# A change to a kernel

A Trainium2 kernel in Tile for eight cores. Each change is traced through the code before it is run; then its result is given, and at the end why.

## The inputs

From the reference program:

~~~python
D_MODEL = 1024
BATCH = 1
SEQ = 2048
DEPTH = 1
CHUNK = 64
Q_BLOCK = 128
EPS = 1e-6
SB_HEADS = 8
SB_HEAD_DIM = 64
SB_WIDTH = SB_HEADS * SB_HEAD_DIM
MLA_HEADS = 8
MLA_NOPE_DIM = 64
MLA_ROPE_DIM = 32
MLA_V_DIM = 64
MLA_Q_LORA = 384
MLA_KV_LORA = 256
MLA_QK_DIM = MLA_NOPE_DIM + MLA_ROPE_DIM
MLA_WIDTH = MLA_HEADS * MLA_V_DIM
ROPE_THETA = 10000.0
N_BRANCH = 2
IN_SPLIT_SIZES = (SB_WIDTH, SB_WIDTH, SB_WIDTH, SB_WIDTH,
                  MLA_Q_LORA, MLA_KV_LORA, MLA_ROPE_DIM, MLA_WIDTH,
                  N_BRANCH * D_MODEL)
IN_COLS = sum(IN_SPLIT_SIZES)
kernel_name = "hybrid_stickbreaking_mla_gated_block"
_drawn_inputs = setup_float32
def setup_float32(seed: int = 0) -> dict:
    key = jax.random.key(0)
    ks = jax.random.split(key, 16)
    f32 = jnp.float32
    def nrm(k, shape, fan_in):
        return jax.random.normal(k, shape, f32) * (fan_in ** -0.5)
    def gain(k, n):
        return 1.0 + 0.01 * jax.random.normal(k, (DEPTH, n), f32)
    return {
        "x": jax.random.normal(ks[0], (BATCH, SEQ, D_MODEL), f32),
        "norm_in_g": gain(ks[1], D_MODEL),
        "w_in": nrm(ks[2], (DEPTH, D_MODEL, IN_COLS), D_MODEL),
        "b_gate": 0.1 * jax.random.normal(ks[3], (DEPTH, N_BRANCH * D_MODEL), f32),
        "q_norm_g": gain(ks[4], MLA_Q_LORA),
        "w_q_up": nrm(ks[5], (DEPTH, MLA_Q_LORA, MLA_HEADS * MLA_QK_DIM), MLA_Q_LORA),
        "kv_norm_g": gain(ks[6], MLA_KV_LORA),
        "w_kv_up": nrm(ks[7], (DEPTH, MLA_KV_LORA, MLA_HEADS * (MLA_NOPE_DIM + MLA_V_DIM)), MLA_KV_LORA),
        "w_o_sb": nrm(ks[8], (DEPTH, SB_WIDTH, D_MODEL), SB_WIDTH),
        "w_o_mla": nrm(ks[9], (DEPTH, MLA_WIDTH, D_MODEL), MLA_WIDTH),
        "w_out": nrm(ks[10], (DEPTH, D_MODEL, D_MODEL), D_MODEL),
        "norm_f_g": 1.0 + 0.01 * jax.random.normal(ks[11], (D_MODEL,), f32),
    }
def setup_float32(seed=0):
    import zlib
    import numpy as np
    out = dict(_drawn_inputs(seed))
    spreads = {}
    factors = {'norm_in_g': 8.0, 'b_gate': 7.292, 'q_norm_g': 8.0, 'kv_norm_g': 8.0, 'norm_f_g': 5.653}
    for name, (base, spread) in spreads.items():
        noise = np.random.default_rng([zlib.crc32(name.encode()), seed]).standard_normal(out[name].shape)
        drawn = base * np.exp(spread * noise) if base else spread * noise
        out[name] = __import__('jax').numpy.asarray(drawn.astype(out[name].dtype))
    for name, factor in factors.items():
        out[name] = (out[name] * factor).astype(out[name].dtype)
    return out
def setup_inputs():
    return {k: jnp.asarray(v).astype(jnp.bfloat16) for k, v in setup_float32(0).items()}
~~~

## The kernel

This version passes the check below. Parts that the changes do not touch are left out, as marked.

~~~python
import numpy as np
import ml_dtypes
import concourse.bass as bass
from concourse import mybir
F32 = mybir.dt.float32
BF = mybir.dt.bfloat16
HF = mybir.dt.float16
ALU = mybir.AluOpType
AF = mybir.ActivationFunctionType
AX = mybir.AxisListType
GROUPS = [list(range(8))]
EPS = 1e-6
# ... lines 13 to 15 left out
def _rope_table():
    half = 16
# ... lines 18 to 23 left out
        for hh in range(4):
# ... lines 25 to 43 left out
    c[127, 1216:1344] = 1.0
    c[:, 768:896] = NEG
    c[64:128, 896:960] = NEG
    return c.astype(ml_dtypes.bfloat16)
def kernel(tc, ins, outs):
    nc = tc.nc
    out = outs[0]
    x = ins["x"]
# ... lines 52 to 60 stand in the diff
                    incs.append(cc.remote_dma_broadcast_einops(o, i, remote_sem=s, rearrange="R p S f -> S p R f"))
                else:
                    incs.append(cc.remote_dma_broadcast_einops(o, i, remote_sem=s, repeat="R p f -> S p R f"))
            for (o, i, kind), s, n in zip(pairs, cc.sems, incs):
                cc.wait_inc(s, n, acquire=[o])
    def after(ins_, dep):
        tc.add_manual_dep(ins_.ins, dep.ins.name, mybir.DependencyInfo(mybir.DependencyClass.Sync, mybir.DependencyReason.DATA), reason="queue order of the loads")
    ps = tc.psum_pool(name="ps", bufs=1)
    P = tc.sbuf_pool(name="pers", bufs=1)
    man = tc.manual_schedule(engines={ET.PE, ET.Activation, ET.DVE, ET.SP, ET.Pool})
    with ps as ps, P as P, man:
        def zt(name="z"):
            return ps.tile([128, 1024], F32, name=name, tag="z", bufs=3)
        def split(z, a):
            return z[:].rearrange("p (a b) -> p a b", a=a)
        cst = P.tile([128, 1344], BF, name="cst")
        ident = cst[:, 0:128]
        tri1 = cst[:, 256:384]
        tri2 = cst[:, 128:384]
        mask_m1 = cst[:, 384:448]
# ... lines 81 to 85 left out
        last = cst[:, 1216:1344]
        identh = P.tile([128, 128], HF, name="identh")
        zeros = P.tile([128, 1], F32, name="zeros")
        nhalf = P.tile([128, 1], F32, name="nhalf")
        x_sb = P.tile([128, 2, 1024], BF, name="x_sb")
        xT = P.tile([128, 8, 256], HF, name="xT")
        vecT = P.tile([128, 32], F32, name="vecT")
        gfb = P.tile([128, 1024], BF, name="gfb")
# ... lines 94 to 97 left out
        nM = P.tile([97, 2, 2048], HF, name="nM")
        vaug = P.tile([128, 16, 65], HF, name="vaug")
        gsig = P.tile([128, 16, 256], HF, name="gsig")
        silug = P.tile([128, 8, 256], HF, name="silug")
        wgr = P.tile([128, 8, 8, 2, 64], BF, name="wgr", tag="wgr", bufs=1)
# ... lines 103 to 110 left out
        L = {3: P.tile([128, 16, 512], HF, name="L3", tag="L3", bufs=1)}
        def qcols(tile, lo, hi, Q, c0):
            return tile[lo:hi, Q * 512 + c0:(Q + 1) * 512]
        def soft(Q, pr):
            c0 = 256 if pr == 2 * Q + 1 else 0
            diag = pr >= 2 * Q
            z = zt("zs")
            for i, (kk, qq, lo) in enumerate(((nKQ, nQK, 0), (nQK, nKQ, 64))):
                kt = 2 * pr + i
                nc.tensor.matmul(z[:, i * 512 + c0:(i + 1) * 512], kk[lo:lo + 64, kt * 128:(kt + 1) * 128], qcols(qq, lo, lo + 64, Q, c0), start=True, stop=not diag)
            if diag:
                nc.tensor.matmul(z[:, c0:c0 + 128], ident, tri1, start=False, stop=True)
                nc.tensor.matmul(z[:, 512 + c0:768 + c0], ident, tri2, start=False, stop=True)
            nc.scalar.activation(L[Q][:, 2 * pr:2 * pr + 2, c0:512], split(z, 2)[:, :, c0:512], AF.Softplus)
        soft_list = [(Q, pr) for Q in (3, 2, 1, 0) for pr in range(2 * Q + 1, -1, -1)]
        def softs(n):
            for _ in range(n):
# ... lines 128 to 144 stand in the diff
                carry[Q, kt] = None
            elif kt == nk - 2:
                carry[Q, kt] = (Lq[:, nk - 1, 256:512], 256)
            else:
                s = P.tile([128, 512], HF, name="s", tag="s", bufs=14)
                if kt == nk - 3:
                    nc.vector.memset(s[:, 0:256], 0.0)
                    nc.vector.tensor_tensor(s[:, 256:512], Lq[:, nk - 1, 256:512], Lq[:, nk - 2, 256:512], ALU.add)
                else:
                    nc.vector.tensor_tensor(s[:], carry[Q, kt + 1][0], Lq[:, kt + 1, :], ALU.add)
                carry[Q, kt] = (s[:], 0)
        order = [(Q, kt) for Q in (3, 2, 1, 0) for kt in range(4 * Q + 3, -1, -1)]
        done = [0]
        def soft_ready(Q, kt):
            return all((Q, pr) not in soft_list for pr in range((kt + 1) // 2, 2 * Q + 2))
        def more(n, lim):
            for _ in range(n):
# ... lines 162 to 173 stand in the diff
            wc = S.tile([128, 8, 672], BF, name="wc", tag="wc", bufs=1)
# ... lines 175 to 189 stand in the diff
            nc.sync.dma_start(out=wc[:], in_=win_v[:, :, 2048:2720])
            nc.sync.dma_start(out=wqu[:], in_=ins["w_q_up"][0].rearrange("(k p) c -> p k c", p=128))
            nc.sync.dma_start(out=wkvu[:], in_=ins["w_kv_up"][0].rearrange("(k p) c -> p k c", p=128))
            nc.sync.dma_start(out=wv[:], in_=win_v[:, :, 1024:1536])
# ... lines 194 to 204 stand in the diff
                nc.vector.tensor_scalar(st[:, 2 + t:3 + t], st[:, t:t + 1], 1.0 / 1024, EPS, ALU.mult, ALU.add)
                nc.scalar.activation(st[:, 2 + t:3 + t], st[:, 2 + t:3 + t], AF.Abs_reciprocal_sqrt)
                nc.vector.tensor_scalar(dg[:, t, :], identh[:], st[:, 2 + t:3 + t], None, ALU.mult)
                hp = zt("hp")
                hps.append(hp)
                for k in range(8):
                    nc.tensor.matmul(hp[:, k * 128:(k + 1) * 128], x_sb[:, t, k * 128:(k + 1) * 128], dg[:, t, :], start=True, stop=True)
            for t in range(2):
                ts_ = slice(t * 128, (t + 1) * 128)
# ... lines 214 to 224 stand in the diff
                for e in range(2):
                    nc.scalar.mul(dv[:, 0:2, e, :], zz[e * 64:e * 64 + 64, 0:2], scale)
                for e in range(2):
                    last = nc.vector.tensor_scalar_mul(dv[:, 2:4, e, :], zz[e * 64:e * 64 + 64, 2:4], scale)
                return last
            sQK = S.tile([128, 8, 256], HF, name="sQK")
            for i in range(2):
                z = zt()
                for e in range(4):
                    c0 = (i * 4 + e) * 128
                    for k in range(8):
                        nc.tensor.matmul(z[:, e * 256:(e + 1) * 256], wqk[:, k, c0:c0 + 128], xT[:, k, :], start=(k == 0), stop=(k == 7))
                qk_done = heads(z, sQK[i * 64:(i + 1) * 64], slice(0, 256), 0.125 if i == 0 else 1.0)
            rQK = S.tile([128, 8, 256], HF, name="rQK")
            rKQ = S.tile([128, 8, 256], HF, name="rKQ")
            a2a([(rQK[:], sQK[:], "a2a"), (rKQ[0:64], sQK[64:128], "a2a"), (rKQ[64:128], sQK[0:64], "a2a")])
            wg = S.tile([128, 8, 1024], BF, name="wg", tag="wqk", bufs=1)
            for i in range(2):
                d = nc.sync.dma_start(out=wg[:, :, i * 512:(i + 1) * 512], in_=win_v[:, :, (1536, 2720)[i]:(2048, 3232)[i]])
# ... lines 244 to 249 stand in the diff
            nc.vector.tensor_copy(wkr[:, :, 48:64], wc[:, :, 640:656])
            wqr = S.tile([128, 3, 2, 8, 32], BF, name="wqr")
            wqu_v = wqu[:].rearrange("p k (h e) -> p k h e", e=96)
            wqn = S.tile([128, 3, 8, 64], BF, name="wqn")
            wkn = S.tile([128, 2, 8, 64], BF, name="wkn")
            wkv_v = wkvu[:].rearrange("p k (h e) -> p k h e", e=128)
            for j in range(3):
# ... lines 257 to 266 left out
            for j in (0, 1, 2, 5, 3, 4):
                for k in range(8):
                    lw = wkr[:, k, :] if j == 5 else wc[:, k, j * 128:(j + 1) * 128]
                    nc.tensor.matmul(dsts[j], lw, xT[:, k, :], start=(k == 0), stop=(k == 7))
                if j == 2:
                    nc.scalar.activation(sq[:, 0:3, :], latA[:, 0:768].rearrange("p (a b) -> p a b", a=3), AF.Square)
            nc.scalar.activation(sq[:, 3:5, :], latB[:, 0:512].rearrange("p (a b) -> p a b", a=2), AF.Square)
            sM = S.tile([96, 8, 512], HF, name="sM", tag="sM", bufs=1)
            kt1 = S.tile([32, 256], F32, name="kt1")
            kt2 = S.tile([32, 256], F32, name="kt2")
            nc.vector.tensor_tensor(kt1[:], latA[0:32, 768:1024], rope[0:32, 0, :], ALU.mult)
            nc.vector.tensor_tensor(kt2[:], latA[32:64, 768:1024], rope[32:64, 1, :], ALU.mult)
# ... lines 279 to 290 stand in the diff
                    nc.tensor.matmul(zv[t][:], xT[:, k, t * 128:(t + 1) * 128], wv[:, k, :], start=(k == 0), stop=(k == 7))
                if t == 0:
                    for b, js in ((0, (0, 1, 2)), (1, (3, 4))):
                        for i, j in enumerate(js):
                            nc.tensor.matmul(latB[:, 512 + b * 256:768 + b * 256], ones[:], sq[:, j, :], start=(i == 0), stop=(i == len(js) - 1))
            cn = S.tile([128, 5, 256], HF, name="cn")
            inv = S.tile([128, 2, 256], F32, name="inv")
            nc.vector.tensor_scalar(inv[:, 0, :], latB[:, 512:768], 384.0 * EPS, None, ALU.add)
            nc.vector.tensor_scalar(inv[:, 1, :], latB[:, 768:1024], 256.0 * EPS, None, ALU.add)
            nc.scalar.activation(inv[:], inv[:], AF.Abs_reciprocal_sqrt)
            for j in range(5):
# ... lines 302 to 310 stand in the diff
                    for j in range(3):
                        o = (v * 2 + q4) * 256
                        nc.tensor.matmul(z[:, o:o + 256], wqr[:, j, v, q4 * 4:q4 * 4 + 4, :], cn[:, j, :], start=(j == 0), stop=(j == 2))
            r1 = S.tile([128, 2, 256], F32, name="r1")
            r2 = S.tile([128, 2, 256], F32, name="r2")
            zz = split(z, 4)
# ... lines 317 to 373 stand in the diff
            def gate_tanh(i):
                if i >= 4:
                    sl = silug[:, (i - 4) * 4:(i - 3) * 4, :]
                    th = S.tile([128, 4, 256], HF, name="th", tag="th", bufs=1)
                    nc.scalar.activation(th[:], sl, AF.Tanh, scale=0.5)
                    nc.vector.scalar_tensor_tensor(sl, th[:], 1.0, sl, ALU.add, ALU.mult)
                else:
                    sl = gsig[:, i * 4:i * 4 + 4, :]
                    nc.scalar.activation(sl, sl, AF.Tanh, scale=0.5)
# ... lines 383 to 392 left out
            def sb_z(Q, pr):
                c0 = 256 if pr == 2 * Q + 1 else 0
                z = zt("zb")
                for i in (1, 0):
                    kt = 2 * pr + i
                    b = i * 512
                    ca = carry[Q, kt]
                    nc.tensor.matmul(z[:, b + c0:b + 512], negU, L[Q][:, kt, c0:512], start=True, stop=ca is None)
                    if ca is not None:
                        nc.tensor.matmul(z[:, b + ca[1]:b + 512], negI, ca[0], start=False, stop=True)
                w = S.tile([128, 2, 512], HF, name="w", tag="w", bufs=3)
                nc.scalar.activation(w[:, :, c0:512], split(z, 2)[:, :, c0:512], AF.Exp)
                return w
            def sb_pv(Q, pr, w):
                if Q not in pvs:
                    pvs[Q] = ps.tile([128, 512], F32, name="pvs", tag="pvs", bufs=1)[:, 0:256].rearrange("p (a b) -> p a b", a=4)
                for i in (1, 0):
                    kt = 2 * pr + i
                    for j in range(max(0, kt - 4 * Q), 4):
                        nc.tensor.matmul(pvs[Q][:, j, :], w[:, i, j * 128:(j + 1) * 128], dV[:, kt, :], start=(kt == 4 * Q + 3 and j == 3), stop=False)
                        if kt == 0:
                            jt = 4 * Q + j
                            nc.tensor.matmul(pvs[Q][:, j, :], last, vN[:, jt, :], start=False, stop=(j == 3))
            def mla_z(Q, pr):
                c0 = 256 if pr == 2 * Q + 1 else 0
                diag = pr >= 2 * Q
                z = zt("zm")
                for i in range(2):
                    kt = 2 * pr + i
                    b = i * 512
                    t2 = kt // 8
                    nc.tensor.matmul(z[:, b + c0:b + 512], nM[:, 1, kt * 128:(kt + 1) * 128], nM[:, 0, Q * 512 + c0:(Q + 1) * 512], start=True, stop=not diag)
                    if diag:
                        o = b + c0
                        m = cst[:, 768:960] if i else mask_m2
                        nc.tensor.matmul(z[:, o:o + 64 + 128 * i], ident, m, start=False, stop=True)
                p = S.tile([128, 2, 512], BF, name="p", tag="p", bufs=3)
                nc.scalar.activation(p[:, :, c0:512], split(z, 2)[:, :, c0:512], AF.Exp)
                return p
            def mla_pv(Q, pr, p):
                if Q not in pvm:
                    pvm[Q] = ps.tile([128, 512], F32, name="pvm", tag="pvm", bufs=1)[:, 0:260].rearrange("p (a b) -> p a b", a=4)
                for i in range(2):
                    kt = 2 * pr + i
# ... lines 437 to 597 stand in the diff
~~~

## The check

Each version is built for the chip and then run in the instruction-level simulator with its race detector on. The run must end, and the outputs must be finite and agree with the reference within bounds. A version can fail by a data race, a semaphore race, a deadlock, NaN or inf, wrong values, a read of memory that it has not written, or a refusal by the build. The simulator fills memory that was never written with NaN and refuses most reads of bytes that still belong to an earlier tile. Tile gives a tile its slot at its first write; tiles of one tag take their slots in the order in which the code first writes them, while other ready work may be reordered; a deadlock over slots is found when the kernel is built.

## Change 1, to the kernel above

~~~diff
--- before.py
+++ after.py
@@ -52,9 +52,9 @@
     w_in = ins["w_in"]
     pid = nc.sync.partition_id()
     ET = mybir.EngineType
-    def a2a(pairs):
+    def a2a(pairs, stream=None):
         outs_ = [o for o, _, _ in pairs]
-        with tc.collective(replica_groups=GROUPS, shared_outs=outs_, sems=len(pairs)) as cc:
+        with tc.collective(replica_groups=GROUPS, shared_outs=outs_, sems=len(pairs), stream=stream) as cc:
             incs = []
             for (o, i, kind), s in zip(pairs, cc.sems):
                 if kind == "a2a":
@@ -128,17 +128,16 @@
                 soft(*soft_list.pop(0))
         carry = {}
         def gate(i):
-            z = zt("zg")
-            for e in range(4):
+            def unit(e):
+                z = zt("zg")
                 for k in range(8):
                     lw = wgr[:, k, (i - 4) * 4 + e, :, :] if i >= 4 else wgl[i // 2][:, k, ((i % 2) * 4 + e) * 128:((i % 2) * 4 + e + 1) * 128]
-                    nc.tensor.matmul(z[:, e * 256:(e + 1) * 256], lw, xT[:, k, :], start=(k == 0), stop=(k == 7))
-                yield
-            if i >= 4:
-                nc.vector.tensor_copy(silug[:, (i - 4) * 4:(i - 3) * 4, :], split(z, 4))
-            else:
-                nc.vector.tensor_tensor(gsig[:, i * 4:i * 4 + 4, :], split(z, 4), vecT[:, 8 + i * 4:12 + i * 4].unsqueeze(2).to_broadcast([128, 4, 256]), ALU.add)
-            yield
+                    nc.tensor.matmul(z[:, 0:256], lw, xT[:, k, :], start=(k == 0), stop=(k == 7))
+                if i >= 4:
+                    nc.vector.tensor_copy(silug[:, (i - 4) * 4 + e, :], z[:, 0:256])
+                else:
+                    nc.vector.tensor_scalar(gsig[:, i * 4 + e, :], z[:, 0:256], vecT[:, 8 + i * 4 + e:9 + i * 4 + e], None, ALU.add)
+            return [lambda e=e: unit(e) for e in range(4)]
         def sums(Q, kt):
             Lq, nk = L[Q], 4 * Q + 4
             if kt == nk - 1:
@@ -162,12 +161,13 @@
                 if done[0] < min(lim, len(order)) and soft_ready(*order[done[0]]):
                     sums(*order[done[0]])
                     done[0] += 1
-        def step(g, n=1):
-            for _ in range(n):
-                next(g, None)
-        def drain(g):
-            for _ in g:
-                pass
+        def mix(u, v):
+            keyed = [((i + 0.5) / len(l), j, f) for j, l in enumerate((u, v)) for i, f in enumerate(l)]
+            return [f for _, _, f in sorted(keyed, key=lambda t: t[:2])]
+        def pace(units, slots):
+            for _ in range(-(-len(units) // slots)):
+                if units:
+                    units.pop(0)()
         with tc.sbuf_pool(name="ph1", bufs=1) as S:
             wqk = S.tile([128, 8, 1024], BF, name="wqk", tag="wqk", bufs=1)
             wv = S.tile([128, 8, 512], BF, name="wv", tag="wv", bufs=1)
@@ -175,15 +175,14 @@
             wqu = S.tile([128, 3, 768], BF, name="wqu")
             wkvu = S.tile([128, 2, 1024], BF, name="wkvu")
             rope = S.tile([128, 2, 256], F32, name="rope")
-            vec = S.tile([32, 128], BF, name="vec")
+            vec = S.tile([8, 128], BF, name="vec")
+            vec2 = S.tile([32, 128], BF, name="vec2")
             st = S.tile([128, 8], F32, name="st")
-            for Q in range(4):
-                nc.sync.dma_start(out=x_sb[(Q % 2) * 64:(Q % 2) * 64 + 64, Q // 2, :], in_=x[0, bass.ds(Q * 512 + pid * 64, 64), :])
+            xv = x[0].rearrange("(t h s) d -> h s t d", t=2, h=2)
+            for h in range(2):
+                nc.sync.dma_start(out=x_sb[h * 64:h * 64 + 64], in_=xv[h, bass.ds(pid * 64, 64)])
             nc.scalar.dma_start(out=cst[:], in_=cd[:, :])
             nc.scalar.dma_start(out=vec[0:8, :], in_=ins["norm_in_g"][0].rearrange("(a b) -> a b", b=128))
-            nc.scalar.dma_start(out=vec[8:24, :], in_=ins["b_gate"][0].rearrange("(a b) -> a b", b=128))
-            nc.scalar.dma_start(out=vec[24:27, :], in_=ins["q_norm_g"][0].rearrange("(a b) -> a b", b=128))
-            nc.scalar.dma_start(out=vec[27:29, :], in_=ins["kv_norm_g"][0].rearrange("(a b) -> a b", b=128))
             nc.scalar.activation(st[:, 7:8], nhalf[:], AF.Abs_reciprocal_sqrt)
             for i in range(2):
                 nc.sync.dma_start(out=wqk[:, :, i * 512:(i + 1) * 512], in_=win_v[:, :, i * 512:(i + 1) * 512])
@@ -194,11 +193,12 @@
             nc.sync.dma_start(out=rope[:], in_=rd[bass.ds(pid, 1), :, :, :].rearrange("o p a b -> (o p) a b"))
             sqj = S.tile([128, 2, 1024], BF, name="sqj", tag="sM", bufs=1)
             nc.scalar.activation(sqj[:, 0], x_sb[:, 0, :], AF.Square, accum_out=st[:, 0:1])
+            nc.scalar.dma_start(out=vec2[0:16, :], in_=ins["b_gate"][0].rearrange("(a b) -> a b", b=128))
+            nc.vector.tensor_copy(identh[:], ident)
             nc.vector.scalar_tensor_tensor(sqj[:, 1], x_sb[:, 1, :], 1.0, x_sb[:, 1, :], ALU.mult, ALU.mult, accum_out=st[:, 1:2])
-            nc.vector.tensor_copy(identh[:], ident)
             vp = ps.tile([128, 2048], BF, name="vp", tag="z", bufs=3)
-            nc.tensor.transpose(vp[:, 0:29], vec[0:29, :], cst[0:29, 0:29])
-            nc.vector.tensor_copy(vecT[:, 0:29], vp[:, 0:29])
+            nc.tensor.transpose(vp[:, 0:8], vec[0:8, :], cst[0:8, 0:8])
+            nc.vector.tensor_copy(vecT[:, 0:8], vp[:, 0:8])
             dg = S.tile([128, 2, 128], HF, name="dg")
             hps = []
             for t in range(2):
@@ -214,11 +214,8 @@
                 nc.vector.tensor_tensor(xT[:, 0:4, ts_], split(hps[t], 8)[:, 0:4], vecT[:, 0:4].unsqueeze(2).to_broadcast([128, 4, 128]), ALU.mult)
                 for k in range(4, 8):
                     nc.scalar.activation(xT[:, k, ts_], hps[t][:, k * 128:(k + 1) * 128], AF.Copy, scale=vecT[:, k:k + 1])
-            gsc = S.tile([128, 5], F32, name="gsc")
-            nc.vector.tensor_scalar_mul(gsc[:, 0:3], vecT[:, 24:27], float(np.sqrt(384.0 / 96.0)))
-            nc.vector.tensor_scalar_mul(gsc[:, 3:5], vecT[:, 27:29], 16.0)
-            ones = S.tile([128, 128], BF, name="ones")
-            nc.vector.memset(ones[:], 1.0)
+            nc.scalar.dma_start(out=vec2[16:19, :], in_=ins["q_norm_g"][0].rearrange("(a b) -> a b", b=128))
+            nc.scalar.dma_start(out=vec2[19:21, :], in_=ins["kv_norm_g"][0].rearrange("(a b) -> a b", b=128))
             def heads(z, dst, cols, scale=1.0):
                 zz = split(z, 4)
                 dv = dst[:, :, cols].rearrange("p (a e) f -> p a e f", e=2)
@@ -244,6 +241,14 @@
                 after(d, qk_done)
             d = nc.sync.dma_start(out=wgl[0][:], in_=win_v[:, :, 3232:4256])
             after(d, qk_done)
+            vp = ps.tile([128, 2048], BF, name="vp2", tag="z", bufs=3)
+            nc.tensor.transpose(vp[:, 0:21], vec2[0:21, :], cst[0:21, 0:21])
+            nc.vector.tensor_copy(vecT[:, 8:29], vp[:, 0:21])
+            gsc = S.tile([128, 5], F32, name="gsc")
+            nc.vector.tensor_scalar_mul(gsc[:, 0:3], vecT[:, 24:27], float(np.sqrt(384.0 / 96.0)))
+            nc.vector.tensor_scalar_mul(gsc[:, 3:5], vecT[:, 27:29], 16.0)
+            ones = S.tile([128, 128], BF, name="ones")
+            nc.vector.memset(ones[:], 1.0)
             wkr = S.tile([128, 8, 64], BF, name="wkr")
             nc.vector.tensor_copy(wkr[:, :, 0:32], wc[:, :, 640:672])
             nc.vector.tensor_copy(wkr[:, :, 32:48], wc[:, :, 656:672])
@@ -279,12 +284,14 @@
             nc.vector.tensor_tensor(kt1[:], kt1[:], kt2[:], ALU.add)
             nc.vector.tensor_copy(nQK[:].rearrange("p (q r f) -> p q r f", q=4, r=8), rQK[:].rearrange("p r (q f) -> p q r f", q=4))
             nc.vector.tensor_copy(nKQ[:].rearrange("p (q r f) -> p q r f", q=4, r=8), rKQ[:].rearrange("p r (q f) -> p q r f", q=4))
-            sVV = S.tile([128, 8, 2, 2, 2, 64], HF, name="sVV")
+            sV = [S.tile([128, 8, 2, 2, 64], HF, name=f"sV{b}") for b in range(2)]
             def vrows(z, b, t):
-                nc.scalar.copy(sVV[:, :, b, t, 0, :], z.rearrange("p (a b) -> p a b", a=8))
+                nc.scalar.copy(sV[b][:, :, t, 0, :], z.rearrange("p (a b) -> p a b", a=8))
             def vdup(b):
-                nc.gpsimd.tensor_copy(sVV[0:64, :, b, :, 1, :], sVV[64:128, :, b, :, 0, :])
-                return nc.gpsimd.tensor_copy(sVV[64:128, :, b, :, 1, :], sVV[0:64, :, b, :, 0, :])
+                nc.gpsimd.tensor_copy(sV[b][0:64, :, :, 1, :], sV[b][64:128, :, :, 0, :])
+                nc.gpsimd.tensor_copy(sV[b][64:128, :, :, 1, :], sV[b][0:64, :, :, 0, :])
+            def send(b):
+                return (rVV[:, b], sV[b][:].rearrange("p s t v f -> p s (t v f)"), "a2a")
             zv = [ps.tile([128, 512], F32, name=f"zv{t}", tag=("pvs", "pvm")[t], bufs=1) for t in range(2)]
             for t in range(2):
                 for k in range(8):
@@ -302,9 +309,15 @@
                 nc.vector.scalar_tensor_tensor(cn[:, j, :], dsts[j], gsc[:, j:j + 1], inv[:, 0 if j < 3 else 1, :], ALU.mult, ALU.mult)
             for t in range(2):
                 vrows(zv[t][:], 0, t)
+            nc.gpsimd.tensor_copy(sM[64:96, :, 256:512], kt1[:].unsqueeze(1).to_broadcast([32, 8, 256]))
             vdup(0)
-            softs(2)
-            nc.gpsimd.tensor_copy(sM[64:96, :, 256:512], kt1[:].unsqueeze(1).to_broadcast([32, 8, 256]))
+            z = zt()
+            for t in range(2):
+                for j in range(2):
+                    nc.tensor.matmul(z[:, t * 512:(t + 1) * 512], cn[:, 3 + j, t * 128:(t + 1) * 128], wkv_v[:, j, :, 64:128], start=(j == 0), stop=(j == 1))
+            for t in range(2):
+                vrows(z[:, t * 512:(t + 1) * 512], 1, t)
+            softs(1)
             z = zt()
             for v in range(2):
                 for q4 in range(2):
@@ -317,57 +330,51 @@
             nc.vector.tensor_tensor(r1[:], zz[:, 0:2], rope[:, 0, :].unsqueeze(1).to_broadcast([128, 2, 256]), ALU.mult)
             nc.vector.tensor_tensor(r2[:], zz[:, 2:4], rope[:, 1, :].unsqueeze(1).to_broadcast([128, 2, 256]), ALU.mult)
             for i in range(4):
-                (nc.vector if i < 3 else nc.gpsimd).tensor_tensor(sM[64:96, :, 0:256].rearrange("p (q i) f -> p i q f", i=4)[:, i], r1[i * 32:(i + 1) * 32], r2[i * 32:(i + 1) * 32], ALU.add)
+                nc.vector.tensor_tensor(sM[64:96, :, 0:256].rearrange("p (q i) f -> p i q f", i=4)[:, i], r1[i * 32:(i + 1) * 32], r2[i * 32:(i + 1) * 32], ALU.add)
+            vdup(1)
             softs(1)
             z = zt()
             for e in range(4):
                 for j in range(3):
                     nc.tensor.matmul(z[:, e * 256:(e + 1) * 256], wqn[:, j, e * 2:e * 2 + 2, :], cn[:, j, :], start=(j == 0), stop=(j == 2))
             heads(z, sM[0:64], slice(0, 256))
-            softs(1)
             z = zt()
             for e in range(4):
                 for j in range(2):
                     nc.tensor.matmul(z[:, e * 256:(e + 1) * 256], wkn[:, j, e * 2:e * 2 + 2, :], cn[:, 3 + j, :], start=(j == 0), stop=(j == 1))
             heads(z, sM[0:64], slice(256, 512))
-            softs(1)
-            z = zt()
-            for t in range(2):
-                for j in range(2):
-                    nc.tensor.matmul(z[:, t * 512:(t + 1) * 512], cn[:, 3 + j, t * 128:(t + 1) * 128], wkv_v[:, j, :, 64:128], start=(j == 0), stop=(j == 1))
-            for t in range(2):
-                vrows(z[:, t * 512:(t + 1) * 512], 1, t)
-            vdup(1)
             rM = S.tile([96, 8, 512], HF, name="rM", tag="wc", bufs=1)
-            rVV = S.tile([128, 8, 512], HF, name="rVV", tag="wv", bufs=1)
-            a2a([(rM[:], sM[:], "a2a"), (rVV[:], sVV[:].rearrange("p s b t v f -> p s (b t v f)"), "a2a")])
+            rVV = S.tile([128, 2, 8, 256], HF, name="rVV", tag="wv", bufs=1)
+            a2a([send(0), send(1), (rM[:], sM[:], "a2a")])
             for k in range(8):
                 nc.gpsimd.tensor_copy(wgr[:, k].rearrange("p h b d -> p b h d"), wg[:, k, :].rearrange("p (b h d) -> p b h d", b=2, h=8))
-            def assemble():
-                for b in (1, 0):
-                    rv = rVV[:].rearrange("p r (b t v f) -> p b t v r f", b=2, t=2, v=2)
+            def assemble_qk():
+                for i in range(2):
+                    got = nc.vector.tensor_copy(nM[0:96, i, :].rearrange("p (q r f) -> p q r f", q=4, r=8), rM[:, :, i * 256:(i + 1) * 256].rearrange("p r (q f) -> p q r f", q=4))
+                return got
+            def assemble_v():
+                for b in range(2):
+                    rv = rVV[:, b].rearrange("p r (t v f) -> p t v r f", t=2, v=2)
                     for hi in range(2):
                         for par in range(2):
                             o = (vaug[:, :, 0:64] if b else vN[:]).rearrange("p (t q j) f -> p t q j f", t=2, q=2)
                             for t in range(2):
-                                got = nc.vector.tensor_copy(o[hi * 64:hi * 64 + 64, t, par], rv[hi * 64:hi * 64 + 64, b, t, par ^ hi, hi::2, :])
-                for i in range(2):
-                    nc.vector.tensor_copy(nM[0:96, i, :].rearrange("p (q r f) -> p q r f", q=4, r=8), rM[:, :, i * 256:(i + 1) * 256].rearrange("p r (q f) -> p q r f", q=4))
-                return got
-            g0 = gate(0)
-            for _ in range(2):
+                                nc.vector.tensor_copy(o[hi * 64:hi * 64 + 64, t, par], rv[hi * 64:hi * 64 + 64, t, par ^ hi, hi::2, :])
+            units = gate(0)
+            while len(soft_list) > 12:
                 softs(1)
-                step(g0, 2)
-                more(8, 16)
-            drain(g0)
-            softs(1)
+                pace(units, len(soft_list) - 11)
+                more(4, 16)
             more(16, 16)
-            got = assemble()
+            got = assemble_qk()
+            assemble_v()
         with tc.sbuf_pool(name="ph2", bufs=1, reuse_waits="tile") as S:
             for Q in range(3):
                 L[Q] = S.tile([128, 4 * Q + 4, 512], HF, name=f"L{Q}", tag=f"L{Q}", bufs=1)
             wgl.append(S.tile([128, 8, 1024], BF, name="wgl1", tag="wgl1", bufs=1))
             wo = S.tile([128, 2, 4, 1024], BF, name="wo")
+            gfb2 = S.tile([128, 512], BF, name="gfb2")
+            x4 = S.tile([128, 2, 512], BF, name="x4")
             pvs, pvm = {}, {}
             osend = [S.tile([128, 8, 64], BF, name=f"os{t}") for t in range(4)]
             orecv = [S.tile([128, 8, 64], BF, name=f"or{t}") for t in range(4)]
@@ -437,161 +444,186 @@
                     for j in range(max(0, kt - 4 * Q), 4):
                         nc.tensor.matmul(pvm[Q][:, j, :], p[:, i, j * 128:(j + 1) * 128], vaug[:, kt, :], start=(kt == 0 and j == 0), stop=(kt == 4 * Q + 3))
             def mla_max(Q):
-                t, R0 = Q // 2, (Q % 2) * 4
                 mc = S.tile([128, 4, 2], F32, name="mc", tag="mc", bufs=2)
+                mb = S.tile([128, 4], HF, name="mb", tag="mb", bufs=2)
                 nc2 = Q // 2 + 1
-                for j in range(4):
-                    nk = 4 * Q + j + 1
-                    for c in range(nc2):
-                        n = min(8, nk - c * 8)
-                        last = c == nc2 - 1
-                        z = zt("zx")
-                        for hh in range((n + 3) // 4):
-                            m = min(4, n - hh * 4)
-                            fin = last and hh == (n + 3) // 4 - 1
-                            nc.tensor.matmul(z[:, hh * 512:hh * 512 + m * 128], nM[0:96, 0, (4 * Q + j) * 128:(4 * Q + j + 1) * 128], nM[0:96, 1, (c * 8 + hh * 4) * 128:(c * 8 + hh * 4 + m) * 128], start=True, stop=not fin)
-                            if fin:
-                                nc.tensor.matmul(z[:, n * 128 - 64:n * 128], ident, mask_m1, start=False, stop=True)
-                        nc.vector.tensor_reduce(mc[:, j, c:c + 1], z[:, 0:n * 128], AX.X, ALU.max)
-                        yield
-                mb = S.tile([128, 4], HF, name="mb", tag="mb", bufs=2)
-                nc.vector.tensor_reduce(mb[:], mc[:, :, 0:nc2], AX.X, ALU.max)
-                yield
-                mt = zt("mt")
-                for j in range(4):
-                    nc.tensor.matmul(mt[0:1, j * 128:(j + 1) * 128], mb[:, j:j + 1], ident, start=True, stop=True)
-                nc.vector.tensor_scalar_mul(nM[96:97, 0, Q * 512:(Q + 1) * 512], mt[0:1, 0:512], -1.0)
-                yield
+                def unit(j, c):
+                    n = min(8, 4 * Q + j + 1 - c * 8)
+                    last = c == nc2 - 1
+                    z = zt("zx")
+                    for hh in range((n + 3) // 4):
+                        m = min(4, n - hh * 4)
+                        fin = last and hh == (n + 3) // 4 - 1
+                        nc.tensor.matmul(z[:, hh * 512:hh * 512 + m * 128], nM[0:96, 0, (4 * Q + j) * 128:(4 * Q + j + 1) * 128], nM[0:96, 1, (c * 8 + hh * 4) * 128:(c * 8 + hh * 4 + m) * 128], start=True, stop=not fin)
+                        if fin:
+                            nc.tensor.matmul(z[:, n * 128 - 64:n * 128], ident, mask_m1, start=False, stop=True)
+                    nc.vector.tensor_reduce(mc[:, j, c:c + 1], z[:, 0:n * 128], AX.X, ALU.max)
+                def most():
+                    nc.vector.tensor_reduce(mb[:], mc[:, :, 0:nc2], AX.X, ALU.max)
+                def turn():
+                    mt = zt("mt")
+                    for j in range(4):
+                        nc.tensor.matmul(mt[0:1, j * 128:(j + 1) * 128], mb[:, j:j + 1], ident, start=True, stop=True)
+                    nc.vector.tensor_scalar_mul(nM[96:97, 0, Q * 512:(Q + 1) * 512], mt[0:1, 0:512], -1.0)
+                us = [lambda j=j, c=c: unit(j, c) for j in range(4) for c in range(nc2)]
+                if Q == 0:
+                    us = [lambda i=i: (unit(2 * i, 0), unit(2 * i + 1, 0)) for i in range(2)]
+                return us + [most, turn]
             def finish_quad(Q):
-                t, R0 = Q // 2, (Q % 2) * 4
                 ob = S.tile([128, 4, 128], BF, name="ob", tag="ob", bufs=2)
                 rec = S.tile([128, 4, 1], F32, name="rec", tag="rec", bufs=2)
                 nc.vector.reciprocal(rec[:], pvm[Q][:, :, 64:65])
                 nc.vector.tensor_scalar_mul(ob[:, :, 0:64], pvs[Q], 0.5)
                 nc.vector.tensor_tensor(ob[:, :, 64:128], pvm[Q][:, :, 0:64], rec[:].to_broadcast([128, 4, 64]), ALU.mult)
-                yield
-                tr = ps.tile([128, 2048], BF, name="tr", tag="z", bufs=3)
-                for j in range(4):
-                    nc.tensor.transpose(tr[:, j * 128:(j + 1) * 128], ob[:, j, :], ident)
-                nc.vector.tensor_copy(osend[Q][:], tr[:, 0:512].rearrange("p (a b) -> p a b", a=8))
-                a2a([(orecv[Q][:], osend[Q][:], "a2a")])
-                yield
-            def final(Qs):
-                n = 64 * len(Qs)
-                a, t = Qs[0] * 64, Qs[0] // 2
-                lo = a % 128
-                cols, prt = slice(a, a + n), slice(lo, lo + n)
-                og = S.tile([128, 2, 4, 128], BF, name="og", tag="og", bufs=2)
-                for Q in Qs:
-                    o = (Q - Qs[0]) * 64
-                    qs = slice(Q * 64, Q * 64 + 64)
-                    for br in range(2):
-                        b = slice(br * 64, br * 64 + 64)
-                        for par in range(2):
-                            nc.vector.tensor_tensor(og[par * 64:par * 64 + 64, br, :, o:o + 64], orecv[Q][b, par::2, :], silug[b, par::2, qs], ALU.mult)
-                mT = S.tile([128, 8, 128], BF, name="mT", tag="mT", bufs=2)
-                yield "A"
-                for half in range(2):
-                    y = zt("y")
-                    for br in range(2):
-                        for c4 in range(4):
-                            ct = half * 4 + c4
-                            for hp in range(4):
-                                nc.tensor.matmul(y[:, br * 512 + c4 * n:br * 512 + (c4 + 1) * n], wo[:, br, hp, ct * 128:(ct + 1) * 128], og[:, br, hp, 0:n], start=(hp == 0), stop=(hp == 3))
-                        yield
-                    t1 = S.tile([128, 4, 128], BF, name="t1", tag="t1", bufs=2)
-                    t2 = S.tile([128, 4, 128], BF, name="t2", tag="t2", bufs=2)
-                    for br, tt in ((0, t1), (1, t2)):
-                        nc.vector.scalar_tensor_tensor(tt[:, :, 0:n], gsig[:, br * 8 + half * 4:br * 8 + half * 4 + 4, cols], 1.0, y[:, br * 512:br * 512 + 4 * n].rearrange("p (a b) -> p a b", a=4), ALU.add, ALU.mult)
-                    nc.vector.tensor_tensor(mT[:, half * 4:half * 4 + 4, 0:n], t1[:, :, 0:n], t2[:, :, 0:n], ALU.add)
-                yield "B"
-                r = S.tile([128, 1024], F32, name="r", tag={2: "L2", 1: "L1", 0: "L0"}[Qs[0]], bufs=1)
-                st = S.tile([128, 4], F32, name="st2", tag="st2", bufs=2)
-                j2 = S.tile([128, 1024], BF, name="j2", tag="j2", bufs=1)
-                z = zt("zo")
-                for half in range(2):
+                def turn():
+                    tr = ps.tile([128, 2048], BF, name="tr", tag="z", bufs=3)
+                    for j in range(4):
+                        nc.tensor.transpose(tr[:, j * 128:(j + 1) * 128], ob[:, j, :], ident)
+                    nc.vector.tensor_copy(osend[Q][:], tr[:, 0:512].rearrange("p (a b) -> p a b", a=8))
+                    a2a([(orecv[Q][:], osend[Q][:], "a2a")])
+                return turn
+            class Final:
+                def __init__(self, Qs):
+                    self.Qs, self.n = Qs, 64 * len(Qs)
+                    self.cols = slice(Qs[0] * 64, Qs[0] * 64 + self.n)
+                    self.og = S.tile([128, 2, 4, 128], BF, name="og", tag="og", bufs=2)
+                    self.mT = S.tile([128, 8, 128], BF, name="mT", tag="mT", bufs=2)
+                    self.st = S.tile([128, 4], F32, name="st2", tag="st2", bufs=3)
+                    self.t1 = {}
+                def gated(self):
+                    for Q in self.Qs:
+                        o = (Q - self.Qs[0]) * 64
+                        qs = slice(Q * 64, Q * 64 + 64)
+                        for br in range(2):
+                            b = slice(br * 64, br * 64 + 64)
+                            for par in range(2):
+                                nc.vector.tensor_tensor(self.og[par * 64:par * 64 + 64, br, :, o:o + 64], orecv[Q][b, par::2, :], silug[b, par::2, qs], ALU.mult)
+                def y(self, br, part):
+                    n = self.n
+                    w = 512 // n
+                    c0 = part * w
+                    z = zt("y")
+                    for c in range(w):
+                        for hp in range(4):
+                            nc.tensor.matmul(z[:, c * n:(c + 1) * n], wo[:, br, hp, (c0 + c) * 128:(c0 + c + 1) * 128], self.og[:, br, hp, 0:n], start=(hp == 0), stop=(hp == 3))
+                    tt = S.tile([128, w, n], BF, name="tt", tag="tt", bufs=4)
+                    nc.vector.scalar_tensor_tensor(tt[:], gsig[:, br * 8 + c0:br * 8 + c0 + w, self.cols], 1.0, z[:, 0:512].rearrange("p (a b) -> p a b", a=w), ALU.add, ALU.mult)
+                    if br == 0:
+                        self.t1[part] = tt
+                    else:
+                        nc.vector.tensor_tensor(self.mT[:, c0:c0 + w, 0:n], self.t1[part][:], tt[:], ALU.add)
+                def ys(self):
+                    return [lambda br=br, p=p: self.y(br, p) for p in range(self.n // 64) for br in range(2)]
+                def project(self, half):
+                    hs = slice(half * 512, (half + 1) * 512)
+                    if half == 0:
+                        self.r = S.tile([128, 1024], F32, name="r", tag="L2", bufs=1)
+                    z = zt("zo")
                     for ct in range(8):
-                        nc.tensor.matmul(z[prt, half * 512:(half + 1) * 512], mT[:, ct, 0:n], wout[:, ct, half * 512:(half + 1) * 512], start=(ct == 0), stop=(ct == 7))
-                    hs = slice(half * 512, (half + 1) * 512)
-                    nc.vector.scalar_tensor_tensor(r[prt, hs], z[prt, hs], 0.5, x_sb[prt, t, hs], ALU.mult, ALU.add)
-                    nc.scalar.activation(j2[prt, hs], r[prt, hs], AF.Square, accum_out=st[prt, half:half + 1])
-                    if half == 0:
-                        nc.vector.tensor_scalar(st[prt, 2:3], st[prt, 0:1], 1.0 / 1024, EPS, ALU.mult, ALU.add)
-                        yield
-                yield "C"
-                nc.scalar.activation(st[prt, 3:4], st[prt, 1:2], AF.Abs_reciprocal_sqrt, scale=1.0 / 1024, bias=st[prt, 2:3])
-                of = S.tile([128, 2, 512], BF, name="of", tag="of", bufs=2)
-                evp, evt = {2: (P, "L3"), 1: (P, "wgr"), 0: (S, "wgl1")}[Qs[0]]
-                ev = evp.tile([128, 2, 8, 512], BF, name="ev", tag=evt, bufs=1)
-                for half in range(2):
-                    hs = slice(half * 512, (half + 1) * 512)
-                    nc.vector.scalar_tensor_tensor(of[prt, half], r[prt, hs], st[prt, 3:4], gfb[prt, hs], ALU.mult, ALU.mult)
-                a2a([(ev[prt, half], of[prt, half], "ag") for half in range(2)])
-                for half in range(2):
-                    for Q in Qs:
-                        p0 = (Q % 2) * 64
+                        nc.tensor.matmul(z[:, 0:512], self.mT[:, ct, :], wout[:, ct, hs], start=(ct == 0), stop=(ct == 7))
+                    nc.vector.scalar_tensor_tensor(self.r[:, hs], z[:, 0:512], 0.5, x_sb[:, self.Qs[0] // 2, hs], ALU.mult, ALU.add)
+                    j2 = S.tile([128, 512], BF, name="j2", tag="j2", bufs=1)
+                    nc.scalar.activation(j2[:], self.r[:, hs], AF.Square, accum_out=self.st[:, half:half + 1])
+                def norm(self):
+                    st = self.st
+                    nc.vector.tensor_scalar(st[:, 2:3], st[:, 0:1], 1.0 / 1024, EPS, ALU.mult, ALU.add)
+                    nc.vector.scalar_tensor_tensor(st[:, 3:4], st[:, 1:2], 1.0 / 1024, st[:, 2:3], ALU.mult, ALU.add)
+                    nc.gpsimd.tensor_tensor(st[:, 2:3], st[:, 3:4], nhalf[:], ALU.pow)
+                    of = S.tile([128, 2, 512], BF, name="of", tag="of", bufs=1)
+                    ev = P.tile([128, 2, 8, 512], BF, name="ev", tag="L3", bufs=1)
+                    for half in range(2):
+                        hs = slice(half * 512, (half + 1) * 512)
+                        nc.vector.scalar_tensor_tensor(of[:, half], self.r[:, hs], st[:, 2:3], gfb[:, hs], ALU.mult, ALU.mult)
+                    a2a([(ev[:, half], of[:, half], "ag") for half in range(2)], stream="out")
+                    for half in range(2):
+                        for Q in self.Qs:
+                            p0 = (Q % 2) * 64
+                            ov = out[0, Q * 512:(Q + 1) * 512, half * 512:(half + 1) * 512].rearrange("(r p) d -> p r d", p=64)
+                            nc.sync.dma_start(out=ov, in_=ev[p0:p0 + 64, half])
+                def project64(self):
+                    Q = self.Qs[0]
+                    z = zt("zo")
+                    for ct in range(8):
+                        for half in range(2):
+                            nc.tensor.matmul(z[half * 64:half * 64 + 64, 0:512], self.mT[:, ct, 0:64], wout[:, ct, half * 512:(half + 1) * 512], start=(ct == 0), stop=(ct == 7))
+                    self.r = S.tile([128, 512], F32, name="r64", tag=f"L{Q}", bufs=1)
+                    j2 = S.tile([128, 512], BF, name="j2", tag="j2", bufs=1)
+                    nc.vector.scalar_tensor_tensor(self.r[:], z[:, 0:512], 0.5, x4[:, Q, :], ALU.mult, ALU.add)
+                    nc.scalar.activation(j2[:], self.r[:], AF.Square, accum_out=self.st[:, 0:1])
+                def norm64(self):
+                    Q, st = self.Qs[0], self.st
+                    for a, b in ((0, 64), (64, 0)):
+                        nc.vector.tensor_scalar(st[a:a + 64, 1:2], st[b:b + 64, 0:1], 1.0 / 1024, EPS, ALU.mult, ALU.add)
+                    nc.vector.scalar_tensor_tensor(st[:, 3:4], st[:, 0:1], 1.0 / 1024, st[:, 1:2], ALU.mult, ALU.add)
+                    nc.gpsimd.tensor_tensor(st[:, 2:3], st[:, 3:4], nhalf[:], ALU.pow)
+                    of = S.tile([128, 512], BF, name="of64", tag="of", bufs=1)
+                    nc.vector.scalar_tensor_tensor(of[:], self.r[:], st[:, 2:3], gfb2[:], ALU.mult, ALU.mult)
+                    evp, evt = {1: (P, "wgr"), 0: (S, "wgl1")}[Q]
+                    ev = evp.tile([128, 8, 512], BF, name="ev64", tag=evt, bufs=1)
+                    a2a([(ev[:], of[:], "ag")], stream="out")
+                    for half in range(2):
                         ov = out[0, Q * 512:(Q + 1) * 512, half * 512:(half + 1) * 512].rearrange("(r p) d -> p r d", p=64)
-                        nc.sync.dma_start(out=ov, in_=ev[p0:p0 + 64, half])
-                yield
-            def chain(*gs):
-                for g in gs:
-                    yield from g
+                        nc.sync.dma_start(out=ov, in_=ev[half * 64:half * 64 + 64])
             d = nc.sync.dma_start(out=wgl[1][:], in_=win_v[:, :, 4256:5280])
             after(d, got)
             for i in range(2):
                 d = nc.sync.dma_start(out=wo[:, i], in_=ins[("w_o_sb", "w_o_mla")[i]][0].rearrange("(h p) c -> p h c", p=128))
                 after(d, got)
             nc.sync.dma_start(out=gfb[:], in_=ins["norm_f_g"].rearrange("(o d) -> o d", o=1).to_broadcast([128, 1024]))
-            fill = chain(mla_max(3), gate(1))
+            for half in range(2):
+                hp_ = slice(half * 64, half * 64 + 64)
+                nc.sync.dma_start(out=gfb2[hp_], in_=ins["norm_f_g"][half * 512:(half + 1) * 512].rearrange("(o d) -> o d", o=1).to_broadcast([64, 512]))
+                for Q in range(2):
+                    nc.sync.dma_start(out=x4[hp_, Q, :], in_=x_sb[Q * 64:Q * 64 + 64, 0, half * 512:(half + 1) * 512])
+            units = mix(mla_max(3), gate(1))
             while soft_list:
                 softs(1)
-                step(fill, 2 if len(soft_list) % 2 else 1)
+                pace(units, len(soft_list) + 1)
                 if len(soft_list) == 5:
                     diffv()
-            drain(fill)
             wout = P.tile([128, 8, 1024], BF, name="wout", tag="wgl0", bufs=1)
             nc.sync.dma_start(out=wout[:], in_=ins["w_out"][0].rearrange("(k p) c -> p k c", p=128))
-            f = {Q: final(q) for Q, q in ((2, (2, 3)), (1, (1,)), (0, (0,)))}
-            def upto(g, mark):
-                for v in g:
-                    if v == mark:
-                        return
-            fills = {3: (gate(4), mla_max(2), gate(5)), 2: (mla_max(1), gate(2)), 1: (mla_max(0), gate(3)), 0: ()}
-            tanhs = {3: (), 2: (0, 1, 4, 5), 1: (2, 3), 0: ()}
-            pend = None
+            f2, f1 = Final((2, 3)), Final((1,))
+            def tanh(*gs):
+                return [lambda g=g: gate_tanh(g) for g in gs]
+            work = {
+                3: lambda: mix(gate(4) + tanh(0) + gate(5) + tanh(4, 1) + gate(2) + tanh(5), mla_max(2)),
+                2: lambda: mix(gate(3) + tanh(2), mla_max(1)) + tanh(3),
+                1: lambda: mla_max(0) + [f2.gated] + f2.ys() + [lambda: f2.project(0), lambda: f2.project(1), f2.norm],
+                0: lambda: [f1.gated],
+            }
+            prev, turn = None, None
             for Q in (3, 2, 1, 0):
-                fill = chain(*([pend] if pend else []), *fills[Q])
                 n = 2 * Q + 2
-                pp = None
+                units = work[Q]()
+                slots = 2 * n
                 for i in range(n):
-                    pr = n - 1 - i
-                    w = sb_z(Q, pr)
-                    if pp is not None:
-                        mla_pv(Q, i - 1, pp)
-                    step(fill)
-                    pp = mla_z(Q, i)
-                    if Q == 2 and i < 4:
-                        gate_tanh(tanhs[Q][i])
-                    sb_pv(Q, pr, w)
+                    w = sb_z(Q, n - 1 - i)
+                    if prev:
+                        sb_pv(prev[0], prev[2], prev[3])
+                    pace(units, slots)
+                    slots -= 1
+                    p = mla_z(Q, i)
+                    if prev:
+                        mla_pv(prev[0], prev[1], prev[4])
+                        if prev[0] != Q:
+                            units.insert(min(1, len(units)), finish_quad(prev[0]))
                     more(2, 40)
-                    step(fill, 1 if Q > 1 else 3)
-                    if Q == 0 and i == 0:
-                        upto(f[2], "A")
-                mla_pv(Q, n - 1, pp)
-                drain(fill)
-                if Q == 1:
-                    gate_tanh(2)
-                    gate_tanh(3)
-                pend = finish_quad(Q)
-                step(pend)
-            next(f[2])
-            step(pend)
-            upto(f[2], "B")
-            upto(f[2], "C")
-            upto(f[1], "A")
-            step(f[2])
-            upto(f[1], "B")
-            upto(f[1], "C")
-            upto(f[0], "A")
-            step(f[1])
-            drain(f[0])
+                    pace(units, slots)
+                    slots -= 1
+                    prev = (Q, i, n - 1 - i, w, p)
+            sb_pv(0, 0, prev[3])
+            mla_pv(0, 1, prev[4])
+            turn = finish_quad(0)
+            ys = f1.ys()
+            ys[0]()
+            turn()
+            f0 = Final((0,))
+            ys[1]()
+            f1.project64()
+            f0.gated()
+            f1.norm64()
+            for u in f0.ys():
+                u()
+            f0.project64()
+            f0.norm64()
~~~

### Trace

1. Hunks in order.
 - `a2a` gains `stream=None`, passed to `tc.collective`.
 - `gate` becomes four closures, each with its own z tile (tag "z", 3 slots).
 - `step`/`drain` give way to `mix` and `pace`.
 - `vec` splits into `vec` (8 rows) and `vec2` (21 rows used). `x_sb` loads in two DMAs. `vecT` is written in two parts, and `gsc`/`ones` move later.
 - `sVV` becomes `sV[0..1]`, and `rVV` becomes [128, 2, 8, 256]. The value-up matmul moves earlier, and `assemble` splits in two.
 - Phase 2 adds `gfb2` and `x4`. `mla_max` and `finish_quad` return closures. `final` becomes class `Final`, with 64-row forms `project64`/`norm64` and a GpSimd `ALU.pow`.
 - The main loop is rewritten with the `work` table, `pace` and `prev`; the tail is rewritten.

2. Vectors. Does any consumer read `vecT[:, 8:29]` before `tensor_copy(vecT[:, 8:29], vp[:, 0:21])`? Before that copy, only columns 0:8 are read, for xT. `gsc` now follows it, and `gate(0)` comes much later. `vec2` rows 0:16, 16:19 and 19:21 are all loaded, so the 21-row transpose reads only written rows. The columns agree: 16 + 3 + 2 = 21, so `vecT[:, 24:27]` is q_norm and `vecT[:, 27:29]` is kv_norm, as before.

3. x layout. `"(t h s) d -> h s t d"` with t=2, h=2 gives s=512. Row t*1024 + h*512 + pid*64 lands at partition h*64, column t. The old form put block Q at half Q%2, column Q//2, which is the same placement.

4. Value exchange. Each `sV[b]` holds 8*2*2*64 elements, so the send is [128, 8, 256], matching `rVV[:, b]`. `vdup(0)` follows both `vrows(…, 0, t)`, and `vdup(1)` follows its two. The reader's view `"p r (t v f)"` matches the sender's order. Nothing open here.

5. Softplus count. `soft_list` has 8+6+4+2 = 20 entries. Two `softs(1)` leave 18, and the `> 12` loop takes six more, so exactly the eight Q=3 pairs go into `L[3]` before `L[2]` exists. is followed by a last trip that calls `pace(units, 1)`, so `gate(0)` is complete by then. In phase 2 the last trip has an empty list and also calls `pace(units, 1)`, so `mla_max(3)` is complete before `mla_z(3, 0)`.

6. Tag reuse in phase 2. `r` takes L2 in the Q=1 round, after `sb_z(2, …)` has last read it. `r64` for Q=1 takes L1 after the loop, and `ev64` takes wgr and wgl1, whose gates finished in rounds 3 and 2. `pvs[Q]` is first written at i=1, in `sb_pv(prev…)`, after `finish_quad` of the previous quad has been called at i=0. Space: x4 2 KiB and gfb2 1 KiB are added; `of` loses one 2 KiB buffer and `j2` 1 KiB. There is no growth worth a sum.

7. `project64` writes two partition halves of one bank with two open groups. Does one group's `start` clear the other's bits? The halves are quadrants 0-1 and 2-3. The Trainium skill's PSUM page states that zero regions are bank × quadrants written, so the groups are independent. `norm64` reads st[b] at another partition half, with one SBUF tensor input; the two writes cover partitions 0-63 and 64-127. Whether `ALU.pow` on GpSimd or the `stream` argument is accepted, the Trainium skill does not say; the value of `nhalf` is in left-out lines.

8. The main loop, run by hand. Order in a trip: `sb_z`, `sb_pv(prev)`, `pace`, `mla_z`, `mla_pv(prev)`, then `units.insert(min(1, len(units)), finish_quad(prev[0]))` when the quad changed, then `more`, then the second `pace`. The exchange that fills `orecv[Q]` is inside the inserted `turn`, `a2a([(orecv[Q][:], osend[Q][:], "a2a")])`. So at i=0 the first `pace` comes ahead of the insertion.

9. Q=1. `mla_max(0)` gives 2 + most + turn = 4 units. With gated, 4 ys, two projects and norm, the total is 12. slots = 8, so the first `pace` pops ceil(12/8) = 2, the two max units. The list is then [most, turn, f2.gated, …], and `turn` of quad 2 goes in at index 1. The next `pace` has 11 units over 7 slots and pops 2: most and the quad-2 turn. `f2.gated` comes later still. `orecv[3]` was filled in round 2. Quad 2 and 3 data precede `f2.gated`.

10. Q=0. `work[0]` returns `[f1.gated]`, one unit. n = 2, slots = 4. At i=0, `sb_z(0, 1)` and `sb_pv(1, …)` run, then `pace(units, 4)`: `-(-1 // 4)` = -(-1) = 1, so one unit is popped and called. That unit is `f1.gated`, whose body is `nc.vector.tensor_tensor(self.og[…], orecv[Q][b, par::2, :], silug[…], ALU.mult)` with Q = 1.

11. Who has written `orecv[1]` by then? Its only writer is `turn` of `finish_quad(1)`. `finish_quad(1)` is called only at `if prev[0] != Q`, which is after this `pace` in the same trip, after `mla_pv(1, 3, …)`. Does an earlier trip call it? In round 1 at i=0, `prev[0]` is 2, and at i=1..3 it equals Q. So no. After the insertion the list holds only `turn` (min(1, 0) = 0), and the second `pace`, with 1 unit over 3 slots, runs it. The exchange is therefore emitted after the read of its result.

12. Can the dependency tracking reorder this? It follows emission order: a read emitted before the first write has no producer to wait for, and the write becomes a later access. `orecv` is four separate tiles (`name=f"or{t}"`), each written once, so no earlier contents of `orecv[1]` exist. The slot is given at the first write, which has not been emitted. The removed code ran `upto(f[1], "A")` only after round 1's `pend` had been drained in round 0's `fill`; the new order lost that.

13. Tail, briefly. `turn = finish_quad(0)` is followed by `turn()` before `f0.gated()`, so quad 0 is in order. `project64` of f1 follows both its ys. Only quad 1 is misordered.

14. Weighing. The early `f1.gated` is certain, since it depends only on Python trip counts: four VectorE instructions read `orecv[1]` before anything writes it. That reads unwritten or foreign bytes. NaN or wrong rows for quad 1 would only follow from it. The forecast is a failure by a read of memory never written.

Verdict before the run: it reads memory that it has not written, or goes out of bounds (chance of passing: 4 in 100).

### Result

The version read memory that it had not written, or went out of bounds.

~~~text
concourse.bass_interp.WorkerFailure: Worker process crashed during simulation: 1 (exit code 1), 2 (exit code 1), 3 (exit code 1), 4 (exit code 1), 5 (exit code 1), 6 (exit code 1), 7 (exit code 1), 8 (exit code 1)
Worker 1 raised RuntimeError: Attempt to read data for sbuf tensor or1_633 (id: 84) accessed memory that's potentially conflicting with
- rKQ_272 (line 236, id: 38)
(The other workers' errors are in this exception's `raised`, and on stderr.)
~~~

## Trying a fix

Steps 10 and 11 found it: `or1_633` is `orecv[1]`, read by `f1.gated` ahead of its exchange, over bytes last held by `rKQ_272`. The set-off line is `0: lambda: [f1.gated],`. A repair must queue `f1.gated` behind quad 1's turn; `work[0]` has the only such slip.

~~~diff
--- before.py
+++ after.py
@@ -591,5 +591,5 @@
                 2: lambda: mix(gate(3) + tanh(2), mla_max(1)) + tanh(3),
                 1: lambda: mla_max(0) + [f2.gated] + f2.ys() + [lambda: f2.project(0), lambda: f2.project(1), f2.norm],
-                0: lambda: [f1.gated],
+                0: lambda: [],
             }
             prev, turn = None, None
@@ -609,4 +609,6 @@
                         if prev[0] != Q:
                             units.insert(min(1, len(units)), finish_quad(prev[0]))
+                            if Q == 0:
+                                units.append(f1.gated)
                     more(2, 40)
                     pace(units, slots)
~~~

In round 0 the first `pace` finds nothing. The list then becomes turn, gated: two units over three slots pop the turn, and one unit over two slots pops the gating in trip 1, before `ys[0]()`. No tile or count is added. The build already accepted the `pow` and stream arguments, but the tail's numerics and the races of the new output stream were never reached, and may hide a second fault. Chance of passing: 84 in 100.

The patched version passed the check.

The pass confirms that gating quad 1 behind its exchange ends the failure; the patched version was not run on a chip. It cures the fault: `pace` and the change stay, and only the early slot of `f1.gated` is given up. The forecast says "were never reached" of the output stream's races; `f2.norm`, with `stream="out"`, is emitted in round 1, ahead of the failing read. No run tested the other hunks alone.

## Why change 1 failed

Tile orders a read only behind writes that the code has emitted before it. The `acquire=[o]` of `cc.wait_inc` likewise holds this core's later accesses of `o`, not earlier ones, so an exchange emitted after its reader does not protect that read.

Before the change, quad 1's `pend` headed round 0's `fill` and was drained there, and `upto(f[1], "A")` stood in the tail. By the emission order, a chip would gate quad 1 with stale bytes and give wrong rows (not run).

The trace in hindsight. Steps 10 and 11 decide the case, and they hold.

Step 7 left `ALU.pow` on GpSimd, `stream` and the left-out value of `nhalf` open. The failing version reached simulation, so the build took the first two, and the patched version, which keeps all three, agrees with the reference. The builder refusal that step 14 mentions did not occur.

To carry over. When a hand-ordered schedule becomes a list popped by a rate, run the pops for every round, and check that a unit inserted mid-trip is emitted before the unit that reads its result.
